# A change to a kernel

A Trainium2 kernel in raw Bass. Each change is traced through the code before it is run; then its result is given, and at the end why.

## The inputs

From the reference program:

~~~python
D_MODEL = 1024
BATCH = 1
SEQ = 256
DEPTH = 1
CHUNK = 64
Q_BLOCK = 128
SB_HEADS = 8
SB_HEAD_DIM = D_MODEL // SB_HEADS
SB_WIDTH = SB_HEADS * SB_HEAD_DIM
RET_HEADS = 4
RET_KEY_DIM = D_MODEL // RET_HEADS
RET_VAL_DIM = D_MODEL // RET_HEADS
RET_QK_WIDTH = RET_HEADS * RET_KEY_DIM
RET_WIDTH = RET_HEADS * RET_VAL_DIM
ROPE_BASE = 10000.0
EPS = 1e-6
SPLIT_SIZES = (SB_WIDTH, SB_WIDTH, SB_WIDTH, SB_WIDTH,
               RET_QK_WIDTH, RET_QK_WIDTH, RET_WIDTH, RET_WIDTH,
               D_MODEL, D_MODEL)
IN_COLS = sum(SPLIT_SIZES)
SPLIT_POINTS = tuple(int(v) for v in np.cumsum(SPLIT_SIZES)[:-1])
MLA_HEADS = 8
QK_NOPE = 64
QK_ROPE = 32
QK_HEAD = QK_NOPE + QK_ROPE
V_HEAD = 64
Q_LORA = 256
KV_LORA = 128
ROPE_THETA = 10000.0
RWKV_HEADS = 8
RWKV_HEAD = 64
RWKV_DIM = RWKV_HEADS * RWKV_HEAD
DECAY_LORA = 64
AAA_LORA = 64
GATE_LORA = 128
GN_EPS = 64e-5
PEER_HEADS = 8
N_KEYS = 128
N_EXPERTS = N_KEYS * N_KEYS
D_KEY = 256
HALF_KEY = D_KEY // 2
TOPK = 16
def setup_inputs(seed=0):
    out = dict(first_inputs(seed))
    for name, value in second_inputs(seed + 1).items():
        if name != "x":
            out[name + "_2"] = value
    return out
def setup_inputs(seed=0):
    import zlib
    import numpy as np
    out = dict(_drawn_inputs(seed))
    spreads = {}
    factors = {'b_merge': 8.0,
     'sb_q_gain': 8.0,
     'sb_k_gain': 8.0,
     'ret_out_gain': 3.529,
     'norm_mix_2': 5.083,
     'q_a_norm_2': 64.0,
     'w_uq_2': 17.644,
     'kv_a_norm_2': 64.0,
     'q_norm_2': 64.0,
     'k_norm_2': 64.0,
     'w_decay_up_2': 64.0,
     'w_aaa_up_2': 3.545,
     'aaa_base_2': 5.002,
     'k_k_2': 64.0,
     'k_a_2': 7.525,
     'r_k_2': 4.091,
     'ln_x_w_2': 64.0,
     'ln_x_b_2': 200.0,
     'norm_ffn_2': 39.168,
     'w_ukv_2': 5.022,
     'w_o_mla_2': 4.987,
     'decay_base_2': 8.0,
     'w_query_2': 8.0,
     'sub_keys1_2': 8.0,
     'sub_keys2_2': 8.0,
     'expert_down_2': 8.0,
     'expert_up_2': 8.0}
    for name, (base, spread) in spreads.items():
        noise = np.random.default_rng([zlib.crc32(name.encode()), seed]).standard_normal(out[name].shape)
        drawn = base * np.exp(spread * noise) if base else spread * noise
        out[name] = __import__('jax').numpy.asarray(drawn.astype(out[name].dtype))
    for name, factor in factors.items():
        out[name] = (out[name] * factor).astype(out[name].dtype)
    return out
~~~

## The kernel

This version passes the check below. Parts that the changes do not touch are left out, as marked.

~~~python
from contextlib import ExitStack
import numpy as np
import concourse.bass as bass
from concourse import mybir
from concourse.alu_op_type import AluOpType as ALU
F32 = mybir.dt.float32
I32 = mybir.dt.int32
U32 = mybir.dt.uint32
F32R = mybir.dt.float32r
ACT = mybir.ActivationFunctionType
AX = mybir.AxisListType.X
P = 128
S = 256
TT = S // P
D = 1024
KT = D // P
CW = 512
# ... lines 18 to 25 left out
N_KEYS, PEER_H, TOPK = 128, 8, 16
# ... lines 27 to 30 left out
HALF = [slice(0, 64), slice(64, 128)]
T01, T1 = slice(0, 2 * P), slice(2 * P, 3 * P)
def constants():
# ... lines 34 to 38 left out
    tok = np.arange(S, dtype=np.float32)[:, None]
    inv = np.float32(10000.0) ** (-np.arange(0, RET_D, 2, dtype=np.float32) / np.float32(RET_D))
    ang = (tok * inv[None, :]).astype(np.float32).astype(np.float64).reshape(TT, P, RET_D // 2)
    c["cos"] = np.cos(ang).transpose(1, 0, 2).reshape(P, -1)
    c["sin"] = np.sin(ang).transpose(1, 0, 2).reshape(P, -1)
    full = np.arange(S)
# ... lines 45 to 71 left out
    at, where = 0, {}
# ... lines 73 to 76 left out
class Banks:
    def __init__(self):
        self.used, self.at = [0] * 8, {}
    def use(self, key, b):
        assert key not in self.at, key
        self.at[key] = (b, self.used[b])
        self.used[b] += 1
        return self.at[key]
# ... lines 85 to 94 left out
def program(nc, ctx, I, out):
    pe, v, a, g, sp = nc.tensor, nc.vector, nc.scalar, nc.gpsimd, nc.sync
    def sem(name):
        return ctx.enter_context(nc.semaphore(name))
    psum = Banks()
    full = [sem(f"bank{b}_full") for b in range(8)]
    free = [sem(f"bank{b}_free") for b in range(8)]
# ... lines 102 to 108 left out
    squared, rooted, normed, h_biased = sem("squared"), sem("rooted"), sem("normed"), sem("h_biased")
# ... lines 110 to 155 left out
    bank = [ctx.enter_context(nc.psum_tensor(f"bank{b}", [P, CW], F32)).ap() for b in range(8)]
    def fill(key, b):
        b, n = psum.use(key, b)
        if n:
            pe.wait_ge(free[b], n)
        return bank[b]
    def filled(key):
        return full[psum.at[key][0]]
    def emptied(key):
        return free[psum.at[key][0]]
    def held(eng, key):
        b, n = psum.at[key]
        eng.wait_ge(full[b], n + 1)
        return bank[b]
    def clear(eng, key):
        b, n = psum.at[key]
        eng.wait_ge(free[b], n + 1)
    side_next, block_next = [0], [0]
    def side(key):
        side_next[0] += 1
        return fill(key, 4 + (side_next[0] - 1) % 4)
    ident = carve("ident", P)
    hT_at = cursor[0]
    hT = carve("hT", KT, S)
    hT_flat = hT.rearrange("p k n -> p (k n)")
    slot_at = cursor[0]
    slot = [carve(f"slot{j}", KT * CW) for j in range(2)]
    stat = carve("stat", 192)
    col = carve("col", 3)
    cT, cs = carve("cT", KT), carve("cs", KT)
    gain1 = carve("gain1", KT)
    modT = carve("modT", 8, KT)
# ... lines 188 to 194 left out
        at, n = where[name]
# ... lines 196 to 204 left out
    chunks += [(("out2", c), I["w_out_2"][0], c * CW, CW) for c in range(2)]
    chunks += [(("query", c), I["w_query_2"][0], c * CW, CW) for c in range(4)]
    chunk_at = {name: i for i, (name, *_) in enumerate(chunks)}
    chunk_end = {}
    def chunk_view(name):
        i = chunk_at[name]
        n, k = chunks[i][3], chunks[i][1].shape[0] // P
        return slot[i % 2][:, 0:k * n].rearrange("p (k n) -> p k n", k=k)
# ... lines 213 to 224 left out
    ada_w = [P1[:, j, M1:M2 + 1, :].rearrange("p g d -> p (g d)").rearrange("p (k n) -> p k n", k=KT) for j in range(2)]
# ... lines 226 to 241 left out
    oaT, obT = carve("oaT", KT, S), carve("obT", KT, S)
# ... lines 243 to 266 left out
    latT = carve("latT", 3, S)
# ... lines 268 to 279 left out
    omT = hT_flat[:, 0:4 * S].rearrange("p (k n) -> p k n", k=4)
# ... lines 281 to 292 left out
    arT = carve("arT", 4, 2, S)
    betaT, kappaT = carve("betaT", 4, S), carve("kappaT", 4, S)
    ldT, gdT = carve("ldT", 2, S), carve("gdT", S)
    WT = carve("WT", 4, S)
# ... lines 297 to 306 left out
    g_ = P2[:, :, MLA_IN + RD:MLA_IN + 2 * RD]
    NM = P2[:, :, MLA_IN + 2 * RD:MLA_IN + 3 * RD]
    rho = NM
    NMv = NM.rearrange("p t (h n) -> p t h n", h=RH)
    vh = v_.rearrange("p t (h n) -> p t h n", h=RH)
    cursor[0] = temps
    AT, BT, D1, D2, XI, YI, T1_ = (carve(n, TT, RH, RN) for n in ("AT", "BT", "D1", "D2", "XI", "YI", "T1_"))
    cursor[0] = temps
    ysq, yT, aside2 = carve("ysq", TT, RD), carve("yT", 4, S), carve("aside2", TT, D)
    merged2 = P2[:, :, GATES:GATES + D]
    odds = [range(q, RH, 2) for q in range(2)]
    ks, bonus, ys = stat[:, 64:80], stat[:, 80:96], stat[:, 96:112]
    ksv, ysv, bonus_h = (x.rearrange("p (t h) -> p t h", t=TT) for x in (ks, ys, bonus))
    def gate2(i, t, at):
        return P2[:, t, GATES + i * D + at.start:GATES + i * D + at.stop]
    def both(x):
        return x.unsqueeze(1).broadcast_to([P, TT, RD])
    def by_head(x):
        return x.rearrange("p t (h d) -> p t h d", h=RH)
    def each(x):
        return x.unsqueeze(3).broadcast_to([P, TT, RH, RN])
    def mask(x, n=RH):
        return x.unsqueeze(1).broadcast_to([P, n, RN])
    def chunk(t, cp):
        return slice((2 * t + cp) * RN, (2 * t + cp + 1) * RN)
    down_tile = [slot[0][:, j * D:(j + 1) * D] for j in range(3)]
    coeff = [slot[0][:, 3 * D + j * S:3 * D + (j + 1) * S] for j in range(4)]
    up_tile = [slot[1][:, j * D:(j + 1) * D] for j in range(4)]
    cursor[0] = slot_at + 4 * KT * CW
    up_low = [carve(f"up_low{j}", D) for j in range(4)]
    cursor[0] = hT_at
    hT_low = carve("hT_low", KT, S)
    cursor[0] = lasting_top
    dT_low, dT_high, up_hi = [], [], [None] * 4
    for j in range(3):
        dT_low.append(carve(f"dT_low{j}", KT, P))
        dT_high.append(carve(f"dT_high{j}", KT, P))
    hT_high = carve("hT_high", KT, S)
    A_high = [carve(f"A_high{j}", S) for j in range(4)]
    TH = TT * PEER_H
    gates, places = carve("gates", TH, TOPK), carve("places", TH, TOPK, dt=I32)
    gelu_at = cursor[0]
    G = carve("G", N_KEYS, S)
    cursor[0] = gelu_at
    A_low = [carve(f"A_low{n}", S) for n in range(N_KEYS)]
    for j, at in enumerate((4 * 4 * D, 5 * 4 * D, 0, 4 * D)):
        cursor[0] = lasting_top + at
        up_hi[j] = carve(f"up_high{j}", D)
    C_dram = nc.dram_tensor("c_dram", [N_KEYS * N_KEYS * S, 1], F32, kind="Internal").ap()
    turn_banks = ((4, 5), (0, 1), (2, 3))
    KEPT = 64
    HALVES, PAIRS = 4, 2
    cursor[0] = gelu_at + 4 * KEPT * S
    iota, tokens = carve("iota_keys", P), carve("tokens", TT)
    keys, keysT = carve("keys", 2, P), carve("keysT", 2, P)
    qT, sc = carve("qT", 2 * PEER_H, S), carve("sc", TH, 2, N_KEYS)
    peer_tmp = carve("peer_tmp", TT, D)
    s_now, s_rest = carve("s_now", HALVES, N_KEYS), carve("s_rest", HALVES, N_KEYS)
    best, which = carve("best", HALVES, TOPK), carve("which", HALVES, TOPK, dt=U32)
    cand, cand_rest = carve("cand", PAIRS, TOPK, TOPK), carve("cand_rest", PAIRS, TOPK * TOPK)
    best_sum, which_sum = carve("best_sum", PAIRS, TOPK), carve("which_sum", PAIRS, TOPK, dt=U32)
    TP = TT * PAIRS
    top_v, top_at = carve("top_v", TP, TOPK), carve("top_at", TP, TOPK, dt=U32)
    top_key = carve("top_key", TP, 2, TOPK, dt=U32)
    gate_norm = carve("gate_norm", TP)
    rank_u, rank = carve("rank_u", 2, TP, TOPK, dt=U32), carve("rank", 2, TP, TOPK)
    key_of, sel_key = carve("key_of", 2, TP, TOPK), carve("sel_key", 2, TP, TOPK)
    eq = [carve(f"eq{x}", TP, TOPK, TOPK) for x in range(2)]
    cursor[0] = gelu_at
    X_back, gt_back, scaled = carve("X_back", TT, D), carve("gt_back", D), carve("scaled", TT, D)
    def pe_turn(tag, tiles, size=4):
        for k in range(0, len(tiles), size):
            b = fill((tag, k // size), 4 + (k // size) % 4)
            for n in range(size):
                m = pe.transpose(b[:, n * P:(n + 1) * P], tiles[k + n], ident)
            m.then_inc(filled((tag, k // size)), 1)
    def pe_features(tag, tmp, base, t):
        pe.wait_ge(normed, base + t + 1)
        for k in range(0, KT, 4):
            b = fill((tag, t, k // 4), 4 + 2 * t + k // 4)
# ... lines 387 to 407 stand in the diff
            r = row_at[x]
            row = fill(("ada", r), 4 + r % 2)[0:1, :]
            pe.wait_ge(ada_summed, 2 * r + 2)
            pe.matmul(row, lhsT=col[:, 0:1], rhs=ada_acc[r % 2], start=True, stop=True).then_inc(filled(("ada", r)), 1)
    def pe_sb_turn(i, j):
        b = fill(("sbT", i, j), 4 + j)
        pe.wait_ge(sb_normed, 2 * i + j + 1)
        for qk in range(2):
            for t in range(TT):
                m = pe.transpose(b[:, (2 * qk + t) * P:(2 * qk + t + 1) * P], sb_n[j][:, t, qk, :], ident)
        m.then_inc(filled(("sbT", i, j)), 1)
    def pe_sb_score(i, j):
        z, q, k = fill(("sbz", i, j), 6 + j), sb_T[j][:, 0, :], sb_T[j][:, 1, :]
        clear(pe, ("sbT", i, j))
        pe.matmul(z[:, T01], lhsT=k[:, 0:P], rhs=q, start=True, stop=False, skip_group_check=True)
        pe.matmul(z[:, T1], lhsT=k[:, P:], rhs=q[:, P:], start=False, stop=False,
                  skip_group_check=True).then_inc(filled(("sbz", i, j)), 1)
    def pe_sb_keep(i, j):
        z = fill(("sbk", i, j), 6 + j)
        pe.matmul(z[:, T01], lhsT=negtri, rhs=sb_p[j][:, T01], start=False, stop=False, skip_group_check=True)
        pe.matmul(z[:, P:2 * P], lhsT=negones, rhs=sb_p[j][:, T1], start=False, stop=False, skip_group_check=True)
        pe.matmul(z[:, T1], lhsT=negtri, rhs=sb_p[j][:, T1], start=False, stop=True,
                  skip_group_check=True).then_inc(filled(("sbk", i, j)), 1)
    def pe_sb_weigh(i, j):
        o, w = fill(("sbo", i, j), 6 + j), sb_w[j]
        x = [P1[:, t, V_, (2 * i + j) * SB_D:(2 * i + j + 1) * SB_D] for t in range(TT)]
        pe.wait_ge(sb_weights, 2 * i + j + 1)
        pe.matmul(o[:, 0:P], lhsT=w[:, 0:P], rhs=x[0], start=True, stop=True)
        pe.matmul(o[:, P:2 * P], lhsT=w[:, P:2 * P], rhs=x[0], start=True, stop=False)
        pe.matmul(o[:, P:2 * P], lhsT=w[:, T1], rhs=x[1], start=False, stop=True).then_inc(filled(("sbo", i, j)), 1)
    def pe_ret_turn(i, j):
        pe.wait_ge(ret_rotated, 2 * i + j + 1)
        for qk in range(2):
            b = fill(("retT", i, j, qk), 4 + 2 * j + qk)
            for h in range(2):
                for t in range(TT):
                    m = pe.transpose(b[:, (2 * h + t) * P:(2 * h + t + 1) * P], ret_n[j][:, t, qk, h, :], ident)
            m.then_inc(filled(("retT", i, j, qk)), 1)
    def pe_ret_score(i, j):
        z, q, k = fill(("retz", i, j), 4 + 2 * j), ret_T[j][:, 0], ret_T[j][:, 1]
        clear(pe, ("retT", i, j, 1))
        for h in range(2):
            pe.matmul(z[:, T01], lhsT=k[:, h, 0:P], rhs=q[:, h, :], start=(h == 0), stop=False, skip_group_check=True)
            m = pe.matmul(z[:, T1], lhsT=k[:, h, P:], rhs=q[:, h, P:], start=False, stop=(h == 1), skip_group_check=True)
        m.then_inc(filled(("retz", i, j)), 1)
    def pe_ret_weigh(i, j):
        o, w = fill(("reto", i, j), 5 + 2 * j), ret_w[j]
        x = [P1[:, t, RV, (2 * i + j) * RET_D:(2 * i + j + 1) * RET_D] for t in range(TT)]
        clear(pe, ("retz", i, j))
        pe.matmul(o[:, 0:RET_D], lhsT=w[:, 0:P], rhs=x[0], start=True, stop=True)
        pe.matmul(o[:, RET_D:], lhsT=w[:, P:2 * P], rhs=x[0], start=True, stop=False)
        pe.matmul(o[:, RET_D:], lhsT=w[:, T1], rhs=x[1], start=False, stop=True).then_inc(filled(("reto", i, j)), 1)
    def pe_first_block():
        pe.wait_ge(start_in, 48)
        for t in range(TT):
            pe_features("h1", P1[:, :, Q_, :], 0, t)
        for t in range(TT):
            for k in range(2):
                clear(pe, ("h1", t, k))
        pe.wait_ge(constants_set, 3)
        for x in range(40):
            for i in range(4):
                step = {1: pe_sb_turn, 2: pe_sb_score, 4: pe_sb_keep, 5: pe_sb_weigh}.get(x - SB[i])
                if step == pe_sb_turn and i == 0:
                    pe.wait_ge(first_in, 16 * 9)
                if step:
                    step(i, 0)
                    step(i, 1)
            for i in range(2):
                step = {2: pe_ret_turn, 3: pe_ret_score, 4: pe_ret_weigh}.get(x - RET[i])
                if step:
                    step(i, 0)
                    step(i, 1)
            if x == 39:
                for j in range(2):
                    clear(pe, ("sbo", 3, j))
                pe_turn("oaT", tiles_of(P1[:, :, G_, :]))
            pe_block(("in", x // 2), hT, x % 2)
            pe_ada_row(x)
    def pe_merge():
        b = side(("modT",))
# ... lines 489 to 492 left out
        for c in range(2):
            for t in range(TT):
                pe_block(("sb", c), oaT, t)
# ... lines 496 to 499 left out
        for c in range(2):
            for t in range(TT):
                pe_block(("ret", c), obT, t)
# ... lines 503 to 506 left out
        pe_block(("out", 0), hT, 0)
        pe_block(("out", 1), hT, 0)
        pe_block(("out", 0), hT, 1)
        pe_features("h2", P2[:, :, 0:D], 2, 0)
        pe_block(("out", 1), hT, 1)
    def pe_mla_turn(i, j):
        b = fill(("mlaT", i, j), 4 + j)
# ... lines 514 to 518 left out
    def pe_mla_score(i, j):
        z, T = fill(("mlaz", i, j), 4 + j), mla_T[j][0:QH].rearrange("p a n -> p (a n)")
# ... lines 521 to 523 left out
    def pe_mla_keys(i, j):
        b = fill(("mlak", i, j), 4 + j)
# ... lines 526 to 529 left out
    def pe_mla_weigh(i, j):
        o, w = fill(("mlao", i, j), 4 + j), mla_s[j]
# ... lines 532 to 535 left out
    def pe_mla():
        pe.wait_ge(h_biased, 2)
        pe_block(("mla",), hT, 0)
        pe_block(("rw", 0), hT, 0)
        pe_features("h2", P2[:, :, 0:D], 2, 1)
        pe.wait_ge(h_biased, 4)
        pe_block(("mla",), hT, 1)
        pe_block(("rw", 0), hT, 1)
        pe.wait_ge(lat_normed, 4)
        pe_turn("latT", tiles_of(lat), size=3)
        for t in range(TT):
            pe_block(("rw", 1), hT, t)
# ... lines 548 to 551 left out
        for half in range(2):
            for t in range(TT):
                pe_sums(("uq", half, t), latT, w_uq[:, :, half * n:(half + 1) * n], t)
        for half in range(2):
            for t in range(TT):
                pe_sums(("ukv", half, t), latT[:, 2:3, :], w_ukv[:, :, half * CW:(half + 1) * CW], t)
        for j in (2, 3):
            for t in range(TT):
                pe_block(("rw", j), hT, t)
        for i in range(2):
            for q, step in enumerate((None, pe_mla_turn, pe_mla_score, pe_mla_keys)):
# ... lines 563 to 565 left out
                pe_block(("gate", 2 * i + q // 2), hT, q % 2)
# ... lines 567 to 571 left out
    def pe_rwkv():
        for j, n in ((3, 256), (1, CW), (0, CW), (2, CW)):
            for t in range(TT):
                clear(pe, ("rw", j, 0, t))
                b = side(("shift", j, t))
                at = slice(MLA_IN + j * CW, MLA_IN + j * CW + n)
# ... lines 578 to 582 left out
        for t in range(TT):
            b, x = side(("ldT", t)), RW[:, t, 3 * RD:]
# ... lines 585 to 588 left out
        for w in range(2):
            for t in range(TT):
                if w == 0:
                    clear(pe, ("ldT", t))
                tok = slice(t * P, (t + 1) * P)
                pe.matmul(side(("low", t, w)), lhsT=ldT[0:65, w, tok], rhs=lora[0:65, w, :], start=True,
                          stop=True).then_inc(filled(("low", t, w)), 1)
        for t in range(TT):
            clear(pe, ("low", t, 0))
            pe.matmul(side(("upto", t)), lhsT=upto, rhs=sg[:, t, :], start=True,
                      stop=True).then_inc(filled(("upto", t)), 1)
            pe.matmul(side(("below", t)), lhsT=below, rhs=sg[:, t, :], start=True,
                      stop=True).then_inc(filled(("below", t)), 1)
        b = side(("gend",))
# ... lines 603 to 607 left out
        for t in range(TT):
            pe.matmul(side(("gateup", t)), lhsT=gdT[:, t * P:(t + 1) * P], rhs=w_gate, start=True,
# ... lines 610 to 615 left out
        for t in range(TT):
# ... lines 617 to 619 left out
            for q in range(2):
                b = fill(("xi", t, q), 4 + 2 * t + q)
# ... lines 622 to 630 left out
    def pe_pairs(tag, src, t, banks):
        for q in range(2):
            b = fill((tag, t, q), banks[q])
# ... lines 634 to 639 left out
    def pe_invert():
        for i in range(5):
            for t in range(TT):
                b = fill(("n", i, t), 4 + t)
# ... lines 644 to 654 left out
            for t in range(TT):
                bx, by = fill(("x", i, t), t) if i < 4 else None, fill(("y", i, t), 2 + t)
                clear(pe, ("n", i, t))
                for h in range(RH):
                    for rows in HALF:
                        at = slice(h * RN, (h + 1) * RN)
# ... lines 661 to 668 left out
    def pe_states():
        side_next[0] = 0
        for t in range(TT):
            b = side(("bv", t))
            for h in range(RH):
                for rows in HALF:
                    m = pe.matmul(b[rows, h * RN:(h + 1) * RN], lhsT=BT[rows, t, h, :], rhs=vh[rows, t, h, :],
                                  start=True, stop=True)
            m.then_inc(filled(("bv", t)), 1)
            for cp in range(2):
                b = side(("w", t, cp))
                for h in range(RH):
                    m = pe.matmul(b[HALF[h % 2], h // 2 * RN:(h // 2 + 1) * RN],
                                  lhsT=alpha[HALF[cp], t, h * RN:(h + 1) * RN], rhs=YI[HALF[cp], t, h, :],
                                  start=True, stop=True)
                m.then_inc(filled(("w", t, cp)), 1)
            b = side(("u0", t))
            clear(pe, ("bv", t))
            for h in range(RH):
                for rows in HALF:
                    m = pe.matmul(b[rows, h * RN:(h + 1) * RN], lhsT=YI[rows, t, h, :], rhs=T1_[rows, t, h, :],
                                  start=True, stop=True)
            m.then_inc(filled(("u0", t)), 1)
        for t in range(TT):
            for cp in range(2):
                clear(pe, ("w", t, cp))
        for c in range(4):
            t, rows = c // 2, HALF[c % 2]
            for q in range(2):
                b = side(("ws", c, q))
                pe.wait_ge(state_ready, c + 1)
                for h in odds[q]:
                    m = pe.matmul(b[rows, h // 2 * RN:(h // 2 + 1) * RN], lhsT=WT[HALF[q], h // 2, chunk(t, c % 2)],
                                  rhs=states[HALF[q], c, h // 2, :], start=True, stop=True)
                m.then_inc(filled(("ws", c, q)), 1)
            if c == 3:
                break
            b = side(("s", c))
            for q in range(2):
                clear(pe, ("ws", c, q))
            for h in range(RH):
                o = b[HALF[h % 2], h // 2 * RN:(h // 2 + 1) * RN]
                at = slice(h * RN, (h + 1) * RN)
                pe.matmul(o, lhsT=kappa[rows, t, at], rhs=v_[rows, t, at], start=True, stop=False)
                m = pe.matmul(o, lhsT=beta[rows, t, at], rhs=U[rows, t, at], start=False, stop=True)
            m.then_inc(filled(("s", c)), 1)
        for q in range(2):
            clear(pe, ("ws", 3, q))
        for t in range(TT):
            b = side(("yd", t))
            for h in range(RH):
                for rows in HALF:
                    at = slice(h * RN, (h + 1) * RN)
                    pe.matmul(b[rows, at], lhsT=D1[rows, t, h, :], rhs=U[rows, t, at], start=True, stop=False)
                    m = pe.matmul(b[rows, at], lhsT=D2[rows, t, h, :], rhs=v_[rows, t, at], start=False, stop=True)
            m.then_inc(filled(("yd", t)), 1)
            for q in range(2):
                b = side(("ys", t, q))
                for h in odds[q]:
                    for cp in range(2):
                        m = pe.matmul(b[HALF[cp], h // 2 * RN:(h // 2 + 1) * RN],
                                      lhsT=arT[HALF[q], h // 2, 1, chunk(t, cp)],
                                      rhs=states[HALF[q], 2 * t + cp, h // 2, :], start=True, stop=True)
                m.then_inc(filled(("ys", t, q)), 1)
    def pe_mix():
        for k in range(2):
            clear(pe, ("omT", k))
        for part in range(2):
            for t in range(TT):
                pe_block(("o_mla",), omT, t, part, 2)
        pe.wait_ge(y_done, 1)
        pe_turn("yT", tiles_of(y))
        for k in range(2):
            clear(pe, ("yT", k))
        for part in range(2):
            for t in range(TT):
                pe_block(("o_rwkv",), yT, t, part, 2)
        pe.wait_ge(merged_half, 8)
        pe_turn("m2T", tiles_of(merged2))
        for k in range(4):
            clear(pe, ("m2T", k))
# ... lines 750 to 791 stand in the diff
        pe.matmul(o, lhsT=lhs_high.bitcast(F32R), rhs=rhs.bitcast(F32R), start=False, stop=False,
                  skip_group_check=True)
        return pe.matmul(o, lhsT=lhs.bitcast(F32R), rhs=rhs_high.bitcast(F32R), start=False, stop=stop,
                         skip_group_check=True)
    def pe_tile_turn(n):
        pe.wait_ge(down_in[n % 3], 16 * (n // 3 + 1))
        for k4 in range(2):
            b = fill(("turn", n, k4), turn_banks[n % 3][k4])
            for k in range(4):
                m = pe.transpose(b[:, k * P:(k + 1) * P], down_tile[n % 3][:, (4 * k4 + k) * P:(4 * k4 + k + 1) * P], ident)
            m.then_inc(filled(("turn", n, k4)), 1)
    def pe_tile_down(n):
        b = fill(("down", n), 6 + n % 2)[:, 0:S]
        clear(pe, ("turn", n, 0))
        clear(pe, ("turn", n, 1))
        for k in range(KT):
            m = pe_three(b, dT_low[n % 3][:, k, :], dT_high[n % 3][:, k, :], hT_low[:, k, :], hT_high[:, k, :],
                         k == 0, k == KT - 1)
        m.then_inc(filled(("down", n)), 1)
    def pe_tile_up(p):
        pe.wait_ge(weighed, p + 1)
        pe.wait_ge(up_split, p + 1)
        for t in range(TT):
            for half in range(2):
                at = slice(half * CW, (half + 1) * CW)
                m = pe_three(bank[2 * t + half], A_low[p][:, t * P:(t + 1) * P], A_high[p % 4][:, t * P:(t + 1) * P],
                             up_low[p % 4][:, at], up_hi[p % 4][:, at], p == 0, p == N_KEYS - 1)
        m.then_inc(tile_done, 1)
    def pe_experts():
        pe.wait_ge(h_low_ready, 1)
        pe_tile_turn(0)
        pe_tile_turn(1)
        for n in range(N_KEYS):
            if n + 2 < N_KEYS:
                pe_tile_turn(n + 2)
            pe_tile_down(n)
        for b in range(4):
            fill(("acc", b), b)
        for p in range(N_KEYS):
            pe_tile_up(p)
    pe_first_block()
    pe_merge()
    pe_mla()
    pe_rwkv()
    pe_invert()
    pe_states()
    pe_mix()
    pe_query()
    pe_experts()
    def v_turn(tag, dst, n, size=4):
        for k in range(0, n, 2):
            b = held(v, (tag, k))
            v.tensor_copy(dst(k * size, size), b[:, 0:size * P].rearrange("p (k n) -> p k n", k=size)
                          ).then_inc(emptied((tag, k)), 1)
    def by_tile(dst, n):
        return lambda k, c: dst[:, k % n:k % n + c, (k // n) * P:(k // n + 1) * P]
    def v_rstd(dst, sums, count):
        v.wait_ge(count[0], count[1])
        v_own.settle(v.reciprocal(dst, sums))
    def v_norm(tmp, base, t):
        r = stat[:, 2 + t:3 + t]
        v_rstd(r, r, (rooted, base + t + 1))
        v.tensor_scalar(tmp[:, t, :], X[:, t, :], r, None, ALU.mult).then_inc(normed, 1)
    def v_features(tag, gain, bias, t):
        for k in range(2):
            key, to = (tag, t, k), hT[:, 4 * k:4 * k + 4, t * P:(t + 1) * P]
            b = held(v, key).rearrange("p (k n) -> p k n", k=4)
            v.tensor_tensor(to, b, over_tokens(gain, 4 * k, 4), ALU.mult).then_inc(emptied(key), 1)
            if bias is not None:
                clear(v, key)
                v.tensor_tensor(to, to, over_tokens(bias, 4 * k, 4), ALU.add).then_inc(h_biased, 1)
    def v_take(key, dst):
        b = held(v, key)
        v.tensor_copy(dst, b[:, 0:dst.shape[1]]).then_inc(emptied(key), 1)
    def v_ada_sum(x):
        if x in ada_at:
            p = ada_at[x]
            r = p // 2
            acc, w = ada_acc[r % 2][:, p % 2 * AW:(p % 2 + 1) * AW], ada_w[p % 2]
            v.wait_ge(ada_in[p % 2], 16 * (r + 1))
# ... lines 872 to 874 left out
            for k in range(1, KT):
                m = v.scalar_tensor_tensor(acc, w[:, k, :], cs[:, k:k + 1], acc, ALU.mult, ALU.add)
                if k < KT - 1:
# ... lines 878 to 907 left out
    def v_sb_score(i, j):
        z = bank[6 + j]
# ... lines 910 to 939 left out
    def v_first_block():
# ... lines 941 to 950 left out
        for x in range(40):
# ... lines 952 to 980 left out
            if x == 39:
                v_turn("oaT", by_tile(oaT, KT), 4)
# ... lines 983 to 985 left out
    def v_gated(name, part, t, gate, to, merged, aside, count):
        at = slice(part * CW, (part + 1) * CW)
        key = name
        if t == 0:
            b = held(v, key)
            m = v.tensor_tensor(to[:, t, at], b, gate(t, at), ALU.mult)
            m.then_inc(emptied(key), 1)
            clear(v, key)
        else:
            clear(v, key)
            m = v.tensor_tensor(to[:, t, at], aside[:, t, at], gate(t, at), ALU.mult)
            if merged is not None:
                v_own.settle(m)
        if merged is not None:
            v.tensor_tensor(merged[:, t, at], merged[:, t, at], aside[:, t, at], ALU.add).then_inc(merged_half, 1)
        elif t == 1:
            m.then_inc(count, 1)
    def v_merge():
# ... lines 1004 to 1030 left out
        v_turn("obT", by_tile(obT, KT), 4)
# ... lines 1032 to 1034 left out
        v_turn("mT", by_tile(hT, KT), 4)
        for c in range(2):
            at = slice(c * CW, (c + 1) * CW)
# ... lines 1038 to 1105 left out
    def v_mla_score(i, j):
# ... lines 1107 to 1109 left out
        for t, at in enumerate((slice(0, P), slice(P, 3 * P))):
# ... lines 1111 to 1122 left out
    def v_mla():
# ... lines 1124 to 1133 left out
        for half in range(2):
            v_take(("uq", half, 0), Qm[:, 0, half * n:(half + 1) * n])
        for half in range(2):
            v_take(("ukv", half, 0), KVm[:, 0, half * CW:(half + 1) * CW])
        for half in range(2):
            clear(v, ("uq", half, 1))
            clear(v, ("ukv", half, 1))
# ... lines 1141 to 1149 left out
        for dst, src, f, x, n, at in ((qh, Qv, 0, q_gain[:, 0:NOPE], NOPE, 0), (qh, Qv, 1, q_gain[:, NOPE:], ROPE, NOPE),
                                      (kh, KVv, 2, k_gain[:, 0:NOPE], NOPE, 0)):
# ... lines 1152 to 1287 left out
    def v_mix():
# ... lines 1289 to 1302 left out
        for part in range(2):
            for t in range(TT):
                v_gated(("o_mla", part, t), part, t, lambda t, at: gate2(0, t, at), merged2, None, aside2, aside_free)
        for part in range(2):
            for t in range(TT):
                v_gated(("o_rwkv", part, t), part, t, lambda t, at: gate2(1, t, at), aside2, merged2, aside2, None)
        v_turn("m2T", by_tile(hT, KT), 4)
        for c in range(2):
            at = slice(c * CW, (c + 1) * CW)
            b = held(v, ("out2", c, 0, 0))
            v.tensor_tensor(aside2[:, 0, at], b, gt[:, at], ALU.mult).then_inc(emptied(("out2", c, 0, 0)), 1)
            clear(v, ("out2", c, 0, 0))
            v.tensor_tensor(X[:, 0, at], X[:, 0, at], aside2[:, 0, at], ALU.add).then_inc(x_half, 1)
        v_norm(peer_tmp, 4, 0)
        for c in range(2):
            at = slice(c * CW, (c + 1) * CW)
            if c:
                v_features("h3", modT[:, 7, :], modT[:, 3, :], 0)
            clear(v, ("out2", c, 0, 1))
# ... lines 1322 to 1328 left out
    def v_query():
        v_norm(peer_tmp, 4, 1)
        v_features("h3", modT[:, 7, :], modT[:, 3, :], 1)
        b = held(v, ("keysT",))
        v.tensor_copy(keysT, b[:, 0:2 * P].rearrange("p (k n) -> p k n", k=2)).then_inc(emptied(("keysT",)), 1)
        v.wait_ge(h_biased, 8)
        v_high(hT_high, hT).then_inc(h_high_ready, 1)
# ... lines 1336 to 1349 left out
    def v_top(c, t, part):
        sums = cand.rearrange("p o a b -> p o (a b)")
        if part == 0:
            clear(v, ("score", c, t))
# ... lines 1354 to 1356 left out
        elif part == 1:
            v_set_aside(range(HALVES), s_now, best, which, s_rest)
        elif part == 2:
            v_eight(range(HALVES), s_rest, best, 8)
            v_places(range(HALVES), best, which, s_rest)
        elif part == 3:
# ... lines 1363 to 1365 left out
            v_eight(range(PAIRS), sums, best_sum, 0)
            v_set_aside(range(PAIRS), sums, best_sum, which_sum, cand_rest)
        else:
            v_eight(range(PAIRS), cand_rest, best_sum, 8)
            v_places(range(PAIRS), best_sum, which_sum, cand_rest)
            rows = slice(PAIRS * t, PAIRS * (t + 1))
# ... lines 1372 to 1379 left out
    def v_picks(c, part):
        g4 = gates[:, TP * c:TP * (c + 1), :]
        if part == 0:
# ... lines 1383 to 1389 left out
        elif part == 1:
            v_match(0)
            v_keys(0)
        elif part == 2:
            v.tensor_reduce(sel_key[:, 0], eq[0], AX, ALU.add)
            v_match(1)
        elif part == 3:
            v_keys(1)
            v_own.settle(v.tensor_reduce(sel_key[:, 1], eq[1], AX, ALU.add))
        else:
            v_own.settle(v.scalar_tensor_tensor(rank[:, 0], sel_key[:, 0], float(N_KEYS), sel_key[:, 1], ALU.mult, ALU.add))
            for t in range(TT):
                rows = slice(PAIRS * t, PAIRS * (t + 1))
                v.tensor_scalar(places[:, TP * c + PAIRS * t:TP * c + PAIRS * (t + 1), :], rank[:, 0, rows, :], float(S),
# ... lines 1404 to 1408 left out
    def v_tile_turn(n):
        for k4 in range(2):
            key, at = ("turn", n, k4), slice(4 * k4, 4 * k4 + 4)
            b = held(v, key).rearrange("p (k n) -> p k n", k=4)
            v.wait_ge(down_high, 2 * n + k4 + 1)
            v_low(dT_low[n % 3][:, at, :], b, dT_high[n % 3][:, at, :]).then_inc(emptied(key), 1)
    def v_choose():
        for t in range(TT):
            for part in range(5):
                v_top(0, t, part)
        for part in range(5):
            v_picks(0, part)
        held(v, ("query", 3, 0, 1))
        v_low(hT_low, hT, hT_high).then_inc(h_low_ready, 1)
        for c in range(1, 4):
            for t in range(TT):
                for part in range(5):
                    v_top(c, t, part)
                    v_tile_turn(15 * (c - 1) + 5 * t + part)
            for part in range(5):
                v_picks(c, part)
                v_tile_turn(15 * (c - 1) + 10 + part)
# ... lines 1431 to 1443 left out
    def v_experts():
# ... lines 1445 to 1456 left out
        for t in range(TT):
            for half in range(2):
                at = slice(half * CW, (half + 1) * CW)
                v_own.settle(v.tensor_tensor(scaled[:, t, at], bank[2 * t + half], gt_back[:, at], ALU.mult))
# ... lines 1461 to 1473 left out
    def a_take(key, dst):
        b = held(a, key)
        a.copy(dst, b[:, 0:dst.shape[1]]).then_inc(emptied(key), 1)
# ... lines 1477 to 1481 left out
    def a_root(dst, sums, n, eps_col, count):
        a.activation(dst, sums, ACT.Sqrt, bias=col[:, eps_col:eps_col + 1], scale=1.0 / n).then_inc(count, 1)
# ... lines 1484 to 1535 left out
    def a_first_block():
# ... lines 1537 to 1543 left out
        for x in range(40):
# ... lines 1545 to 1575 left out
            if x == 39:
                a_turn("oaT", by_tile(oaT, KT), 4)
# ... lines 1578 to 1581 left out
    def a_merge():
# ... lines 1583 to 1592 left out
        a_turn("obT", by_tile(obT, KT), 4)
# ... lines 1594 to 1596 left out
        a_turn("mT", by_tile(hT, KT), 4)
# ... lines 1598 to 1635 left out
    def a_mla_score(i, j):
        for t, at in enumerate((slice(0, P), slice(P, 3 * P))):
# ... lines 1638 to 1644 left out
    def a_mla():
# ... lines 1646 to 1657 left out
        for half in range(2):
            a_take(("uq", half, 1), Qm[:, 1, half * n:(half + 1) * n])
        for half in range(2):
            a_take(("ukv", half, 1), KVm[:, 1, half * CW:(half + 1) * CW])
        for half in range(2):
            for t in range(TT):
                clear(a, ("uq", half, t))
                clear(a, ("ukv", half, t))
# ... lines 1666 to 1724 left out
    def a_mix():
# ... lines 1726 to 1730 left out
        for part in range(2):
            a_take(("o_mla", part, 1), aside2[:, 1, part * CW:(part + 1) * CW])
        for part in range(2):
            a.wait_ge(aside_free, 2 + part + 1)
            a_take(("o_rwkv", part, 1), aside2[:, 1, part * CW:(part + 1) * CW])
        a_turn("m2T", by_tile(hT, KT), 4)
        a.wait_ge(x_half, 2)
        a_squares(peer_tmp, 4, 0)
        for c in range(2):
            a_take(("out2", c, 0, 1), aside2[:, 1, c * CW:(c + 1) * CW])
    def a_query():
        a.wait_ge(x_added, 4)
        a_squares(peer_tmp, 4, 1)
# ... lines 1744 to 1748 left out
        for c in range(4):
            for t in range(2):
                b = held(a, ("query", c, 0, t))
                a.copy(qT[:, 4 * c + 2 * t:4 * c + 2 * t + 2, :], b.rearrange("p (a n) -> p a n", a=2)
                       ).then_inc(emptied(("query", c, 0, t)), 1)
            for t in range(TT):
                b = held(a, ("score", c, t))
                a.copy(sc[:, 4 * c + 2 * t:4 * c + 2 * t + 2], b.rearrange("p (h a n) -> p h a n", h=2, a=2)
                       ).then_inc(emptied(("score", c, t)), 1)
# ... lines 1758 to 1763 left out
    def a_tile_turn(n):
        if n > 2:
            held(a, ("down", n - 3))
        for k4 in range(2):
            key, at = ("turn", n, k4), slice(4 * k4, 4 * k4 + 4)
            b = held(a, key).rearrange("p (k n) -> p k n", k=4)
            a.copy(dT_high[n % 3][:, at, :].bitcast(F32R), b).then_inc(down_high, 1)
    def a_tile_gelu(n):
        b = held(a, ("down", n))[:, 0:S]
# ... lines 1773 to 1859 left out
    def s_chunks():
        for i, (name, w, c0, n) in enumerate(chunks):
            if i > 1:
# ... lines 1863 to 1865 left out
                held(sp, chunk_end[chunks[i - 2][0]])
            sp.dma_start(chunk_view(name), w[:, c0:c0 + n].rearrange("(k p) n -> p k n", p=P)).then_inc(chunk_in[i % 2], 16)
# ... lines 1868 to 1870 left out
            if name == ("o_rwkv",):
                sp.wait_ge(zeros_set, 1)
                sp.dma_start(C_dram.rearrange("(p a b) o -> p a (b o)", p=P, b=CW),
                             zeros.unsqueeze(1).broadcast_to([P, N_KEYS * S // CW, CW])).then_inc(zeroed, 16)
# ... lines 1875 to 1882 left out
    def s_coeff(p):
        if p > 3:
            sp.wait_ge(gated, p - 3)
        sp.dma_start(coeff[p % 4], C_dram[p * P * S:(p + 1) * P * S].rearrange("(e n) o -> e (n o)", n=S)
                     ).then_inc(coeff_in[p % 4], 16)
    def s_experts():
        held(sp, ("query", 3, 0, 0))
        held(sp, ("query", 3, 0, 1))
# ... lines 1891 to 1907 left out
        for t in range(TT):
            for half in range(2):
                at = slice(half * CW, (half + 1) * CW)
                sp.wait_ge(scaled_ready, 2 * t + half + 1)
# ... lines 1912 to 1916 left out
def kernel(**inputs):
# ... lines 1918 to 1929 left out
    I["x_dram"] = nc.dram_tensor("x_dram", [S, D], F32, kind="Internal").ap()
    I["mod_dram"] = nc.dram_tensor("mod_dram", [1, 6 * D], F32, kind="Internal").ap()
    out = nc.dram_tensor("out_dram", [1, S, D], F32, kind="ExternalOutput").ap()
    build(nc, I, out)
    return run_bass_kernel_spmd(nc, [arrays], core_ids=[0]).results[0]["out_dram"]
~~~

## The check

Each version is built for the chip and then run in the instruction-level simulator with its race detector on. The run must end, and the outputs must be finite and agree with the reference within bounds. A version can fail by a data race, a semaphore race, a deadlock, NaN or inf, wrong values, a read of memory that it has not written, or a refusal by the build. The simulator fills memory that was never written with NaN and refuses most reads of bytes that still belong to an earlier tile.

## Change 1, to the kernel above

~~~diff
--- before.py
+++ after.py
@@ -387,21 +387,23 @@
             for n in range(4):
                 m = pe.transpose(b[:, n * P:(n + 1) * P], tmp[:, t, (k + n) * P:(k + n + 1) * P], ident)
             m.then_inc(filled((tag, t, k // 4)), 1)
-    def pe_sums(key, lhs, w, t):
+    def pe_sums(key, lhs, w, t, aside=None):
         b = block_next[0]
         block_next[0] = (b + 1) % 4
         sums = fill(key, b)[:, 0:w.shape[2]]
         for k in range(w.shape[1]):
+            if aside and k == 6:
+                aside()
             m = pe.matmul(sums, lhsT=lhs[:, k, t * P:(t + 1) * P], rhs=w[:, k, :],
                           start=(k == 0), stop=(k == w.shape[1] - 1))
         m.then_inc(filled(key), 1)
-    def pe_block(name, lhs, t, part=0, parts=1):
+    def pe_block(name, lhs, t, part=0, parts=1, aside=None):
         i = chunk_at[name]
         if t == 0 and part == 0:
             pe.wait_ge(chunk_in[i % 2], 16 * (i // 2 + 1))
         w = chunk_view(name)
         n = w.shape[2] // parts
-        pe_sums((*name, part, t), lhs, w[:, :, part * n:(part + 1) * n], t)
+        pe_sums((*name, part, t), lhs, w[:, :, part * n:(part + 1) * n], t, aside)
         chunk_end[name] = (*name, part, t)
     def pe_ada_row(x):
         if x in row_at:
@@ -750,42 +752,56 @@
         pe_block(("out2", 0), hT, 0)
         pe_block(("out2", 1), hT, 0)
         pe_block(("out2", 0), hT, 1)
-        pe_features("h3", peer_tmp, 4, 0)
-        pe_block(("out2", 1), hT, 1)
+        pe_block(("out2", 1), hT, 1, aside=lambda: pe_features("h3", peer_tmp, 4, 0))
     def pe_query():
-        pe_features("h3", peer_tmp, 4, 1)
         b = fill(("keysT",), 4)
         pe.wait_ge(peer_in, 64)
         for k in range(2):
             m = pe.transpose(b[:, k * P:(k + 1) * P], keys[:, k, :], ident)
         m.then_inc(filled(("keysT",)), 1)
+        pe.wait_ge(h_biased, 6)
+        for c in range(2):
+            pe_query_half(c, 0)
+        pe_features("h3", peer_tmp, 4, 1)
         pe.wait_ge(h_biased, 8)
-        for c in range(4):
-            name = ("query", c)
-            w = chunk_view(name)
+        for c in range(2):
+            pe_query_half(c, 1)
+        clear(pe, ("keysT",))
+        for c in range(2):
+            pe_score(c)
+        for c in (2, 3):
+            pe_query_half(c, None)
+            pe_score(c)
+    def pe_query_half(c, half):
+        name = ("query", c)
+        w = chunk_view(name)
+        tok = slice(0, S) if half is None else slice(half * P, (half + 1) * P)
+        if half != 1:
             pe.wait_ge(chunk_in[chunk_at[name] % 2], 16 * (chunk_at[name] // 2 + 1))
-            for t in range(2):
+        for t in range(2):
+            if half != 1:
                 b = block_next[0]
                 block_next[0] = (b + 1) % 4
-                sums = fill((*name, 0, t), b).rearrange("p (a n) -> p a n", a=2)
+                fill((*name, 0, t), b)
+            sums = bank[psum.at[(*name, 0, t)][0]].rearrange("p (a n) -> p a n", a=2)
+            for k2 in range(2):
+                for k in range(KT):
+                    m = pe.matmul(sums[:, k2, tok], lhsT=w[:, k, (2 * t + k2) * P:(2 * t + k2 + 1) * P], rhs=hT[:, k, tok],
+                                  start=(k == 0), stop=(k == KT - 1))
+            if half != 0:
+                m.then_inc(filled((*name, 0, t)), 1)
+        chunk_end[name] = (*name, 0, 1)
+    def pe_score(c):
+        for t in range(2):
+            clear(pe, ("query", c, 0, t))
+        for t in range(TT):
+            b = side(("score", c, t))
+            o = b.rearrange("p (h a n) -> p h a n", h=2, a=2)
+            for h in range(2):
                 for k2 in range(2):
-                    for k in range(KT):
-                        m = pe.matmul(sums[:, k2, :], lhsT=w[:, k, (2 * t + k2) * P:(2 * t + k2 + 1) * P], rhs=hT[:, k, :],
-                                      start=(k == 0), stop=(k == KT - 1))
-                m.then_inc(filled((*name, 0, t)), 1)
-            chunk_end[name] = (*name, 0, 1)
-            for t in range(2):
-                clear(pe, (*name, 0, t))
-            if c == 0:
-                clear(pe, ("keysT",))
-            for t in range(TT):
-                b = side(("score", c, t))
-                o = b.rearrange("p (h a n) -> p h a n", h=2, a=2)
-                for h in range(2):
-                    for k2 in range(2):
-                        m = pe.matmul(o[:, h, k2, :], lhsT=qT[:, 4 * c + 2 * h + k2, t * P:(t + 1) * P],
-                                      rhs=keysT[:, k2, :], start=True, stop=True)
-                m.then_inc(filled(("score", c, t)), 1)
+                    m = pe.matmul(o[:, h, k2, :], lhsT=qT[:, 4 * c + 2 * h + k2, t * P:(t + 1) * P],
+                                  rhs=keysT[:, k2, :], start=True, stop=True)
+            m.then_inc(filled(("score", c, t)), 1)
     def pe_three(o, lhs, lhs_high, rhs, rhs_high, start, stop):
         pe.matmul(o, lhsT=lhs_high.bitcast(F32R), rhs=rhs_high.bitcast(F32R), start=start, stop=False,
                   skip_group_check=True)
~~~

### Trace

1. The hunks in order.
 - `pe_sums` and `pe_block` gain `aside`, called before the matmul at `k == 6`. It touches block banks 0 to 3 and whatever the callable touches.
 - `pe_mix`: `pe_features("h3", peer_tmp, 4, 0)` moves from before the last out2 block to inside it. It uses banks 4 and 5 and waits on `normed`.
 - `pe_query`: the keysT transposes (bank 4) come first, then half 0 of queries 0 and 1, then `pe_features(..., 1)` (banks 6 and 7), then half 1, then the scores. Waits are `h_biased` 6 and 8.
 - `pe_query_half`: one fill per (c, t), columns by `tok`, one full increment when `half != 0`.
 - `pe_score`: the old score loop, with `clear` on both query keys.

2. The aside. Does `k == 6` exist? out2 has D rows, so `w.shape[1]` = 8 and the aside runs after six matmuls. `block_next` is already advanced, and `pe_features` does not use it: `b = fill((tag, t, k // 4), 4 + 2 * t + k // 4)` gives banks 4 and 5. The open group sits in a bank of 0 to 3. The Trainium skill says a starting matmul clears bits only in its own 2 KiB bank, so the partial sum of six tiles survives the transposes. Matmuls k = 6 and 7 then accumulate with start false. `m` in `pe_features` is a local of that function, so `m.then_inc(filled(key), 1)` still attaches to matmul 7.

3. Can the wait in the aside cycle? PE needs `normed` 5. VectorE gives it in `v_norm(peer_tmp, 4, 0)`, after `rooted` 5. ScalarE's `a_squares(peer_tmp, 4, 0)` needs `x_half` 2, and `x_half` needs out2 (0, t 0) and (1, t 0), both issued earlier. ScalarE does its squares before `a_take(("out2", c, 0, 1))`, so it does not wait first for the unfinished block. VectorE between those points clears `("out2", 0, 0, 1)`, a complete block, then runs `v_features` for t = 0, fed by the aside, and then clears `("out2", 1, 0, 1)`, which PE finishes with no further wait. The chain is acyclic.

4. Does `v_features("h3", ..., 0)` overwrite hT under the open block? It writes `hT[:, 4 * k:4 * k + 4, 0:128]`. Matmuls 6 and 7 read `lhs[:, k, 128:256]`. The out2 blocks with t = 0 read columns 0 to 127, but they precede the transposes in PE order. The Trainium skill states that MATMULs start and complete in program order, so the full increment of bank 4 covers those reads. Disjoint for t = 1, ordered for t = 0.

5. Banks at the start of `pe_query`. keysT fills bank 4 after h3 (0, 0); `fill` waits until VectorE has emptied it, and `v_features` does so in `v_mix`. Previously h3 (1, 0) and (1, 1) came before keysT, but they use banks 6 and 7, so the use order inside each bank is unchanged: bank 4 has h3 (0, 0), keysT, scores; banks 6 and 7 have h3 (1, k), scores. `pe.wait_ge(peer_in, 64)` now stands ahead of the h3 (1) transposes. The loads that raise it are in left-out lines, so whether they depend on something after those transposes is not shown. The keys wait itself remains before the read.

6. Is `h_biased` 6 the right count? h2 gives 2 per t, so 4 after both, in line with `pe.wait_ge(h_biased, 4)` in `pe_mla`. h3 t = 0 gives 5 and 6, t = 1 gives 7 and 8. Only VectorE increments it in the printed code. At 6, all eight k tiles of hT columns 0 to 127 hold h3. Half 0 uses `tok` = 0:128 and reads just those. The count does not need PE's later transposes, so no cycle.

7. Fills for half 0. With out2 in banks b, b+1, b+2, b+3 in order ((0,t0), (1,t0), (0,t1), (1,t1)), query (0,0) takes b, (0,1) b+1, (1,0) b+2, (1,1) b+3. The first two were emptied by VectorE, the other two by `a_take`, ahead of `a_query`. None of those waits on the h3 (1) transposes. Four live banks fit exactly. Chunks query 0 and query 1 need out2 0 and out2 1 finished, which they are; both slots are then resident together.

8. Do h3 (1) transposes arrive for VectorE? `v_query` runs `v_norm(…, 1)`, whose inputs need `x_added` 4 through ScalarE, not PE's half 0. `v_features(…, 1)` waits on banks 6 and 7. PE reaches them after half 0 with only `normed` 6. VectorE then writes hT columns 128 to 255, last read by out2 (1, t 1), which precedes in PE order; the half 0 matmuls read other columns. `h_biased` 8 follows, releasing PE. VectorE next takes keysT, already full. No cycle.

9. Accumulation in the query banks. `sums[:, k2, tok]`: half 0 writes columns 0:128 and 256:384; half 1 writes 128:256 and 384:512. Each k run from start to stop is finished before the next one starts in that bank. Half 1's start clears bits for the whole bank, does it lose half 0? The Trainium skill says bits are cleared and data is kept, and no later matmul adds to half 0 columns. Every one of the 512 columns is written. Half 1 does not refill: it uses `psum.at[(*name, 0, t)][0]`, the same bank, so `use` sees no repeated key.

10. Full increments. For c = 0 and 1, only half 1 increments, once per (c, t); for c = 2 and 3, `half` None passes both `half != 1` and `half != 0`, so fill, chunk wait and increment each happen once. ScalarE's `held` therefore sees complete banks. `chunk_end[name]` = `("query", c, 0, 1)` is the last reader of the slot, so SP loads query 2 over query 0 only after half 1 of t = 1. The half 0 reads are earlier in the same queue.

11. Scores. ScalarE's order is query 0, score 0, query 1, score 1, and so on. PE issues queries 0 and 1, then score 0, which clears query 0 only; ScalarE copies score 0, then query 1, and score 1 waits on that. Query 2 refills banks b and b+1 once query 0 is empty; query 3 refills the other two after query 1. `side` is called in the same sequence as before (score c, t), so its banks and counts are the same. `clear(pe, ("keysT",))` precedes the first read of keysT. qT rows for c are waited for by `clear` on both t. Closed.

12. Later readers. `v_low(hT_low, hT, hT_high)` overwrites hT after `("query", 3, 0, 1)`; query 3 is still the last PE reader of hT. `down_tile` loads still wait on query 3, the last chunk in the slots. `v_high` only reads hT and writes after `h_biased` 8, while PE reads hT too, which is no conflict. Operands stay fp32, N is 128 or 256, and each output stays in one bank.

13. Weighing. No fault follows from the printed lines. The riskiest new access is the split query bank with half 1's starts in it, closed by completed groups and by the single full increment under `half != 0`; next is the half 0 read of hT ahead of VectorE's t = 1 write, closed by disjoint columns. The remaining doubt is the unseen set of waits in front of the `peer_in` loads. The forecast is a pass.

Verdict before the run: it passes the check (chance of passing: 88 in 100).

### Result

The version passed the check.

## Why change 1 passed

A near version deadlocked:

~~~text
DeadlockException: Deadlock detected!
simulate(): machine quiescent with 58 timeline(s) still parked — deadlock:
  core 0 I-11104: parked on SemWait { wait: SyncWait { sync_type: semaphore, id: 106, ant_name: Some("bank6_full"), wait_mode: sem_ge_imm, wait_value: Some(46), wait_reg: None }, receive_overhead_ns: 7 }
  core 0 I-13914: parked on SemWait { wait: SyncWait { sync_type: semaphore, id: 102, ant_name: Some("bank2_full"), wait_mode: sem_ge_imm, wait_value: Some(29), wait_reg: None }, receive_overhead_ns: 8 }
[cut]
~~~

From that version to this one:

~~~diff
--- before.py
+++ after.py
@@ -755,5 +755,5 @@
         pe_block(("out2", 1), hT, 1, aside=lambda: pe_features("h3", peer_tmp, 4, 0))
     def pe_query():
-        b = fill(("keysT",), 6)
+        b = fill(("keysT",), 4)
         pe.wait_ge(peer_in, 64)
         for k in range(2):
~~~

The easiest break is the new order in `pe_query`: the keysT transposes now come before `pe_features("h3", peer_tmp, 4, 1)`, while `v_query` still runs `v_features("h3", ..., 1)` before it copies `held(v, ("keysT",))`. Two queues with opposite orders are safe only if the two keys do not share a PSUM bank.

`pe_features` takes banks by `4 + 2 * t + k // 4`, so t = 1 uses 6 and 7. With `fill(("keysT",), 4)` the earlier user of bank 4 is h3 (0, 0), which VectorE empties in `v_mix`. The next user of bank 4 is a score, issued after `clear(pe, ("keysT",))`. The earlier users of 6 and 7 are m2T 2 and 3, already cleared by PE.

With `fill(("keysT",), 6)`, h3 (1, 0) becomes the next use of bank 6. PE then waits in `fill` with `pe.wait_ge(free[b], n)` for keysT to be emptied, and VectorE waits for h3 (1, 0) before it empties keysT. The park on `bank6_full` at 46 is likely that VectorE wait. The `bank2_full` park at 29 is likely a query bank whose increment stands behind PE's block; the cut message names neither engine.

The rule comes from the code: a bank's next fill waits for its last reader.

On a chip. No chip run of this version is shown, and a pass in the simulator leaves that open.

The trace in hindsight. The forecast was right. Step 8 decided it, with the bank lists of step 5: `v_features(…, 1)` waits on banks 6 and 7, keysT on bank 4, so VectorE can take keysT last. Step 8 has one false phrase, "with only `normed` 6": `pe_features` also calls `fill`, which waits on `free[6]` and `free[7]`. Those waits are met because `pe_mix` clears m2T 2 and 3; this is the very wait that the near version turns into a cycle. Step 13 ranks the split query bank as riskiest and does not name the keysT bank. Steps 5 and 13 left open the unseen waits before the `peer_in` loads; the pass settles in the simulator that they close no cycle. Step 3 rested in part on left-out lines for `rooted`.

To carry over. When a PSUM fill is moved ahead of another on TensorE while the reading engine keeps its old order, check that the two keys use different banks, since the second fill of one bank waits for the first key to be emptied.
